# SBUF pools for the operand sums of the seven-product up-projection, regrouped and reordered

A Trainium2 kernel in Tile, reviewed for correctness before it was run.

## The reference

~~~python
import math
import jax, jax.numpy as jnp
from jax import lax
import numpy as np
D_MODEL = 1024
BATCH = 1
SEQ = 1024
DEPTH = 1
MLA_HEADS = 4
MLA_NOPE = 128
MLA_ROPE = 64
MLA_V = 128
Q_LORA = D_MODEL // 4
KV_LORA = D_MODEL // 8
MLA_QK = MLA_NOPE + MLA_ROPE
MLA_WIDTH = MLA_HEADS * MLA_V
DIFF_HEADS = 4
DIFF_D = 64
DIFF_V = 2 * DIFF_D
DIFF_QK_WIDTH = DIFF_HEADS * 2 * DIFF_D
DIFF_WIDTH = DIFF_HEADS * DIFF_V
MIX_WIDTH = MLA_WIDTH + DIFF_WIDTH
IN_WIDTH = Q_LORA + KV_LORA + MLA_ROPE + 2 * DIFF_QK_WIDTH + DIFF_WIDTH
SPLITS = (Q_LORA, Q_LORA + KV_LORA, Q_LORA + KV_LORA + MLA_ROPE,
          Q_LORA + KV_LORA + MLA_ROPE + DIFF_QK_WIDTH,
          Q_LORA + KV_LORA + MLA_ROPE + 2 * DIFF_QK_WIDTH)
D_FF = 4 * D_MODEL
N_BUCKETS = 32
MAX_DISTANCE = 128
ROPE_THETA = 10000.0
EPS = 1e-6
Q_BLOCK = 128
def _rmsnorm(x, w):
    x32 = x.astype(jnp.float32)
    y = x32 * lax.rsqrt(jnp.mean(x32 * x32, axis=-1, keepdims=True) + EPS)
    return (y * w.astype(jnp.float32)).astype(x.dtype)
def _rotate_half(x):
    x1, x2 = jnp.split(x, 2, axis=-1)
    return jnp.concatenate([-x2, x1], axis=-1)
def _rope_tables(seq, dtype):
    inv = ROPE_THETA ** (-jnp.arange(0, MLA_ROPE, 2, dtype=jnp.float32) / MLA_ROPE)
    ang = jnp.arange(seq, dtype=jnp.float32)[:, None] * inv[None, :]
    ang = jnp.concatenate([ang, ang], axis=-1)
    return jnp.cos(ang).astype(dtype), jnp.sin(ang).astype(dtype)
def _t5_bucket(rel):
    half = N_BUCKETS // 2
    ret = jnp.where(rel > 0, half, 0)
    n = jnp.abs(rel)
    max_exact = half // 2
    large = max_exact + (jnp.log(jnp.maximum(n, 1).astype(jnp.float32) / max_exact)
                         / math.log(MAX_DISTANCE / max_exact)
                         * (half - max_exact)).astype(jnp.int32)
    large = jnp.minimum(large, half - 1)
    return ret + jnp.where(n < max_exact, n, large)
def _query_blocks(q):
    b, s = q.shape[:2]
    qb = q.reshape((b, s // Q_BLOCK, Q_BLOCK) + q.shape[2:])
    return jnp.moveaxis(qb, 1, 0)
def _merge_blocks(o):
    o = jnp.moveaxis(o, 0, 1)
    return o.reshape((o.shape[0], o.shape[1] * o.shape[2]) + o.shape[3:])
def _mla_attention(q, k, v):
    scale = MLA_QK ** -0.5
    def one(qblk):
        s = jnp.einsum('bqhd,bkhd->bhqk', qblk, k).astype(jnp.float32) * scale
        p = jax.nn.softmax(s, axis=-1).astype(v.dtype)
        return jnp.einsum('bhqk,bkhd->bqhd', p, v)
    return _merge_blocks(lax.map(one, _query_blocks(q)))
def _diff_attention(q, k, v, rel_bias, lam):
    seq = q.shape[1]
    scale = DIFF_D ** -0.5
    kpos = jnp.arange(seq, dtype=jnp.int32)
    starts = jnp.arange(seq // Q_BLOCK, dtype=jnp.int32) * Q_BLOCK
    table = rel_bias.astype(jnp.float32)
    def one(args):
        qblk, start = args
        qpos = start + jnp.arange(Q_BLOCK, dtype=jnp.int32)
        bucket = _t5_bucket(kpos[None, :] - qpos[:, None])
        bias = jnp.moveaxis(table[bucket], -1, 0)
        s = jnp.einsum('bqhmd,bkhmd->bmhqk', qblk, k).astype(jnp.float32) * scale + bias
        p = jax.nn.softmax(s, axis=-1)
        a = p[:, 0] - lam * p[:, 1]
        return jnp.einsum('bhqk,bkhd->bqhd', a.astype(v.dtype), v)
    return _merge_blocks(lax.map(one, (_query_blocks(q), starts)))
def first_inputs(seed: int = 0) -> dict:
    key = jax.random.key(seed)
    ks = jax.random.split(key, 24)
    f32 = jnp.float32
    def w(k, shape, fan_in):
        return jax.random.normal(k, shape, f32) * fan_in ** -0.5
    def gain(k, shape):
        return 1.0 + 0.02 * jax.random.normal(k, shape, f32)
    L = DEPTH
    return {
        "x": jax.random.normal(ks[0], (BATCH, SEQ, D_MODEL), f32),
        "attn_norm_w": gain(ks[1], (L, D_MODEL)),
        "w_in": w(ks[2], (L, D_MODEL, IN_WIDTH), D_MODEL),
        "q_a_norm_w": gain(ks[3], (L, Q_LORA)),
        "w_uq": w(ks[4], (L, Q_LORA, MLA_HEADS * MLA_QK), Q_LORA),
        "kv_a_norm_w": gain(ks[5], (L, KV_LORA)),
        "w_ukv": w(ks[6], (L, KV_LORA, MLA_HEADS * (MLA_NOPE + MLA_V)), KV_LORA),
        "mla_q_norm_w": gain(ks[7], (L, MLA_QK)),
        "mla_k_norm_w": gain(ks[8], (L, MLA_QK)),
        "diff_q_norm_w": gain(ks[9], (L, DIFF_D)),
        "diff_k_norm_w": gain(ks[10], (L, DIFF_D)),
        "lambda_q1": 0.1 * jax.random.normal(ks[11], (L, DIFF_D), f32),
        "lambda_k1": 0.1 * jax.random.normal(ks[12], (L, DIFF_D), f32),
        "lambda_q2": 0.1 * jax.random.normal(ks[13], (L, DIFF_D), f32),
        "lambda_k2": 0.1 * jax.random.normal(ks[14], (L, DIFF_D), f32),
        "diff_out_norm_w": gain(ks[15], (L, DIFF_V)),
        "w_out": w(ks[16], (L, MIX_WIDTH, D_MODEL), MIX_WIDTH),
        "mlp_norm_w": gain(ks[17], (L, D_MODEL)),
        "w_up": w(ks[18], (L, D_MODEL, D_FF), D_MODEL),
        "w_down": w(ks[19], (L, D_FF, D_MODEL), D_FF),
        "rel_bias": 0.5 * jax.random.normal(ks[20], (N_BUCKETS, DIFF_HEADS), f32),
    }
def first_block(x, attn_norm_w, w_in, q_a_norm_w, w_uq, kv_a_norm_w, w_ukv,
              mla_q_norm_w, mla_k_norm_w, diff_q_norm_w, diff_k_norm_w,
              lambda_q1, lambda_k1, lambda_q2, lambda_k2, diff_out_norm_w,
              w_out, mlp_norm_w, w_up, w_down, rel_bias):
    b, s, _ = x.shape
    cos, sin = _rope_tables(s, x.dtype)
    for layer in range(DEPTH):
        lam_init = 0.8 - 0.6 * math.exp(-0.3 * layer)
        h = _rmsnorm(x, attn_norm_w[layer])
        proj = h @ w_in[layer]
        c_q, c_kv, k_rope, dq, dk, dv = jnp.split(proj, SPLITS, axis=-1)
        q = (_rmsnorm(c_q, q_a_norm_w[layer]) @ w_uq[layer]).reshape(b, s, MLA_HEADS, MLA_QK)
        q_nope, q_rope = q[..., :MLA_NOPE], q[..., MLA_NOPE:]
        q_rope = q_rope * cos[:, None, :] + _rotate_half(q_rope) * sin[:, None, :]
        kv = (_rmsnorm(c_kv, kv_a_norm_w[layer]) @ w_ukv[layer]).reshape(b, s, MLA_HEADS, MLA_NOPE + MLA_V)
        k_nope, v_mla = kv[..., :MLA_NOPE], kv[..., MLA_NOPE:]
        k_rope = k_rope * cos + _rotate_half(k_rope) * sin
        k_rope = jnp.broadcast_to(k_rope[:, :, None, :], (b, s, MLA_HEADS, MLA_ROPE))
        q_m = _rmsnorm(jnp.concatenate([q_nope, q_rope], axis=-1), mla_q_norm_w[layer])
        k_m = _rmsnorm(jnp.concatenate([k_nope, k_rope], axis=-1), mla_k_norm_w[layer])
        o_mla = _mla_attention(q_m, k_m, v_mla).reshape(b, s, MLA_WIDTH)
        dq = _rmsnorm(dq.reshape(b, s, DIFF_HEADS, 2, DIFF_D), diff_q_norm_w[layer])
        dk = _rmsnorm(dk.reshape(b, s, DIFF_HEADS, 2, DIFF_D), diff_k_norm_w[layer])
        dv = dv.reshape(b, s, DIFF_HEADS, DIFF_V)
        lam = (jnp.exp(jnp.sum(lambda_q1[layer].astype(jnp.float32) * lambda_k1[layer].astype(jnp.float32)))
               - jnp.exp(jnp.sum(lambda_q2[layer].astype(jnp.float32) * lambda_k2[layer].astype(jnp.float32)))
               + lam_init)
        o_d = _diff_attention(dq, dk, dv, rel_bias, lam)
        o_diff = (_rmsnorm(o_d, diff_out_norm_w[layer]) * (1.0 - lam_init)).reshape(b, s, DIFF_WIDTH)
        x = x + jnp.concatenate([o_mla, o_diff], axis=-1) @ w_out[layer]
        h = _rmsnorm(x, mlp_norm_w[layer])
        x = x + jnp.square(jax.nn.relu(h @ w_up[layer])) @ w_down[layer]
    return x
HEAD_DIM = 64
MIX_WIDTH_2 = D_MODEL
POOL_WIDTH = MIX_WIDTH_2 // 4
POOL_GROUPS = 4
POOL_GROUP_DIM = POOL_WIDTH // POOL_GROUPS
POOL_WINDOWS = (2, 4, 8, 16)
FOX_WIDTH = MIX_WIDTH_2 // 2
FOX_HEADS = FOX_WIDTH // HEAD_DIM
MEM_HEADS = 4
MEM_WIDTH = MEM_HEADS * HEAD_DIM
N_MEM = 256
SPLIT_SIZES = (POOL_WIDTH, POOL_WIDTH, FOX_WIDTH, FOX_WIDTH, FOX_WIDTH, FOX_HEADS, FOX_WIDTH, MEM_WIDTH, MEM_WIDTH)
IN_WIDTH_2 = sum(SPLIT_SIZES)
def rms_norm(x, g):
    xf = x.astype(jnp.float32)
    y = xf * lax.rsqrt(jnp.mean(xf * xf, axis=-1, keepdims=True) + EPS)
    return (y * g.astype(jnp.float32)).astype(x.dtype)
def split_cols(proj):
    parts, off = [], 0
    for w in SPLIT_SIZES:
        parts.append(proj[..., off:off + w])
        off += w
    return parts
def to_heads(t, n_heads):
    b, s, _ = t.shape
    return t.reshape(b, s, n_heads, HEAD_DIM).transpose(0, 2, 1, 3)
def from_heads(t):
    b, h, s, d = t.shape
    return t.transpose(0, 2, 1, 3).reshape(b, s, h * d)
def pool_mixer(u, w_pool, scale):
    b, s, _ = u.shape
    uf = u.reshape(b, s, POOL_GROUPS, POOL_GROUP_DIM).astype(jnp.float32)
    csum = jnp.cumsum(uf, axis=1)
    pos = jnp.arange(1, s + 1, dtype=jnp.float32)
    pooled = []
    for g, w in enumerate(POOL_WINDOWS):
        cg = csum[:, :, g]
        lag = jnp.pad(cg, ((0, 0), (w, 0), (0, 0)))[:, :s]
        count = jnp.minimum(pos, float(w))
        pooled.append((cg - lag) / count[None, :, None])
    pooled = jnp.stack(pooled, axis=2)
    d = (pooled - uf).astype(u.dtype)
    y = jnp.einsum('bsgc,gce->bsge', d, w_pool).reshape(b, s, POOL_WIDTH)
    return y * scale
def fox_attention(q, k, v, logf):
    b, h, s, dh = q.shape
    n_blocks = s // Q_BLOCK
    F = jnp.cumsum(logf.astype(jnp.float32), axis=-1)
    qb = q.reshape(b, h, n_blocks, Q_BLOCK, dh).transpose(2, 0, 1, 3, 4)
    Fb = F.reshape(b, h, n_blocks, Q_BLOCK).transpose(2, 0, 1, 3)
    pos_k = jnp.arange(s)
    scale = 1.0 / math.sqrt(dh)
    def block(args):
        qi, Fi, i = args
        logits = jnp.einsum('bhqd,bhkd->bhqk', qi, k).astype(jnp.float32) * scale
        logits = logits + Fi[..., None] - F[:, :, None, :]
        pos_q = i * Q_BLOCK + jnp.arange(Q_BLOCK)
        causal = pos_k[None, :] <= pos_q[:, None]
        logits = jnp.where(causal, logits, -1e30)
        p = jax.nn.softmax(logits, axis=-1)
        return jnp.einsum('bhqk,bhkd->bhqd', p.astype(v.dtype), v)
    out = lax.map(block, (qb, Fb, jnp.arange(n_blocks)))
    return out.transpose(1, 2, 0, 3, 4).reshape(b, h, s, dh)
def memory_attention(q, k, v):
    scale = 1.0 / math.sqrt(q.shape[-1])
    logits = jnp.einsum('bhqd,bhmd->bhqm', q, k).astype(jnp.float32) * scale
    p = jax.nn.softmax(logits, axis=-1)
    return jnp.einsum('bhqm,bhmd->bhqd', p.astype(v.dtype), v)
def second_inputs(seed: int = 0) -> dict:
    key = jax.random.key(seed)
    ks = jax.random.split(key, 16)
    f32 = jnp.float32
    x = jax.random.normal(ks[0], (BATCH, SEQ, D_MODEL), f32)
    mem = jax.random.normal(ks[1], (BATCH, N_MEM, D_MODEL), f32)
    norm_g = 1.0 + 0.02 * jax.random.normal(ks[2], (DEPTH, D_MODEL), f32)
    w_in = jax.random.normal(ks[3], (DEPTH, D_MODEL, IN_WIDTH_2), f32) * D_MODEL ** -0.5
    b_f = 1.0 + 4.0 * jax.random.uniform(ks[4], (DEPTH, FOX_HEADS), f32)
    w_pool = jax.random.normal(ks[5], (DEPTH, POOL_GROUPS, POOL_GROUP_DIM, POOL_GROUP_DIM), f32) * POOL_GROUP_DIM ** -0.5
    pool_scale = 1.0 + 0.02 * jax.random.normal(ks[6], (DEPTH, POOL_WIDTH), f32)
    fox_q_g = 1.0 + 0.02 * jax.random.normal(ks[7], (DEPTH, HEAD_DIM), f32)
    fox_k_g = 1.0 + 0.02 * jax.random.normal(ks[8], (DEPTH, HEAD_DIM), f32)
    mem_norm_g = 1.0 + 0.02 * jax.random.normal(ks[9], (DEPTH, D_MODEL), f32)
    w_mem_kv = jax.random.normal(ks[10], (DEPTH, D_MODEL, 2 * MEM_WIDTH), f32) * D_MODEL ** -0.5
    mem_q_g = 1.0 + 0.02 * jax.random.normal(ks[11], (DEPTH, HEAD_DIM), f32)
    mem_k_g = 1.0 + 0.02 * jax.random.normal(ks[12], (DEPTH, HEAD_DIM), f32)
    w_out = jax.random.normal(ks[13], (DEPTH, MIX_WIDTH_2, D_MODEL), f32) * MIX_WIDTH_2 ** -0.5
    return {"x": x, "mem": mem, "norm_g": norm_g, "w_in": w_in, "b_f": b_f,
            "w_pool": w_pool, "pool_scale": pool_scale, "fox_q_g": fox_q_g,
            "fox_k_g": fox_k_g, "mem_norm_g": mem_norm_g, "w_mem_kv": w_mem_kv,
            "mem_q_g": mem_q_g, "mem_k_g": mem_k_g, "w_out": w_out}
def second_block(x, mem, norm_g, w_in, b_f, w_pool, pool_scale, fox_q_g, fox_k_g,
              mem_norm_g, w_mem_kv, mem_q_g, mem_k_g, w_out):
    for l in range(DEPTH):
        h = rms_norm(x, norm_g[l])
        proj = jnp.einsum('bsd,de->bse', h, w_in[l])
        u_a, g_a, q_b, k_b, v_b, f_b, g_b, q_m, g_m = split_cols(proj)
        y_a = pool_mixer(u_a, w_pool[l], pool_scale[l])
        q = rms_norm(to_heads(q_b, FOX_HEADS), fox_q_g[l])
        k = rms_norm(to_heads(k_b, FOX_HEADS), fox_k_g[l])
        v = to_heads(v_b, FOX_HEADS)
        logf = jax.nn.log_sigmoid((f_b + b_f[l]).astype(jnp.float32)).transpose(0, 2, 1)
        y_b = from_heads(fox_attention(q, k, v, logf))
        mem_n = rms_norm(mem, mem_norm_g[l])
        kv = jnp.einsum('bmd,de->bme', mem_n, w_mem_kv[l])
        k_m = rms_norm(to_heads(kv[..., :MEM_WIDTH], MEM_HEADS), mem_k_g[l])
        v_m = to_heads(kv[..., MEM_WIDTH:], MEM_HEADS)
        q_mh = rms_norm(to_heads(q_m, MEM_HEADS), mem_q_g[l])
        y_m = from_heads(memory_attention(q_mh, k_m, v_m))
        mixed = jnp.concatenate([y_a * jax.nn.silu(g_a),
                                 y_b * jax.nn.silu(g_b),
                                 y_m * jax.nn.silu(g_m)], axis=-1)
        x = x + jnp.einsum('bse,ed->bsd', mixed, w_out[l])
    return x
def setup_inputs(seed=0):
    out = dict(first_inputs(seed))
    for name, value in second_inputs(seed + 1).items():
        if name != "x":
            out[name + "_2"] = value
    return out
def reference(
    x, attn_norm_w, w_in, q_a_norm_w, w_uq, kv_a_norm_w, w_ukv, mla_q_norm_w, mla_k_norm_w,
    diff_q_norm_w, diff_k_norm_w, lambda_q1, lambda_k1, lambda_q2, lambda_k2, diff_out_norm_w,
    w_out, mlp_norm_w, w_up, w_down, rel_bias, mem_2, norm_g_2, w_in_2, b_f_2, w_pool_2,
    pool_scale_2, fox_q_g_2, fox_k_g_2, mem_norm_g_2, w_mem_kv_2, mem_q_g_2, mem_k_g_2, w_out_2,
):
    x = first_block(
        x, attn_norm_w, w_in, q_a_norm_w, w_uq, kv_a_norm_w, w_ukv, mla_q_norm_w, mla_k_norm_w,
        diff_q_norm_w, diff_k_norm_w, lambda_q1, lambda_k1, lambda_q2, lambda_k2,
        diff_out_norm_w, w_out, mlp_norm_w, w_up, w_down, rel_bias,
    )
    return second_block(
        x, mem_2, norm_g_2, w_in_2, b_f_2, w_pool_2, pool_scale_2, fox_q_g_2, fox_k_g_2,
        mem_norm_g_2, w_mem_kv_2, mem_q_g_2, mem_k_g_2, w_out_2,
    )
_drawn_inputs = setup_inputs
def setup_inputs(seed=0):
    import zlib
    import numpy as np
    out = dict(_drawn_inputs(seed))
    spreads = {}
    factors = {'q_a_norm_w': 8.0,
     'kv_a_norm_w': 8.0,
     'mla_q_norm_w': 8.0,
     'mla_k_norm_w': 8.0,
     'diff_q_norm_w': 4.678,
     'diff_k_norm_w': 4.641,
     'lambda_k2': 2.771,
     'diff_out_norm_w': 5.084,
     'mlp_norm_w': 3.349,
     'mem_2': 2.961,
     'norm_g_2': 8.0,
     'pool_scale_2': 8.0,
     'fox_q_g_2': 8.0,
     'fox_k_g_2': 8.0,
     'mem_norm_g_2': 8.0,
     'w_mem_kv_2': 2.992,
     'mem_q_g_2': 8.0,
     'mem_k_g_2': 8.0}
    for name, (base, spread) in spreads.items():
        noise = np.random.default_rng([zlib.crc32(name.encode()), seed]).standard_normal(out[name].shape)
        drawn = base * np.exp(spread * noise) if base else spread * noise
        out[name] = __import__('jax').numpy.asarray(drawn.astype(out[name].dtype))
    for name, factor in factors.items():
        out[name] = (out[name] * factor).astype(out[name].dtype)
    return out
~~~

## The kernel before

This version passed the check below.

Parts that the change does not touch are left out, as marked.

~~~python
import math
from contextlib import ExitStack
import concourse.bass as bass
import concourse.tile as tile
from concourse import mybir
from concourse.bass import ts
from concourse.masks import make_identity
from concourse._compat import with_exitstack
F32 = mybir.dt.float32
FR = mybir.dt.float32r
BF16 = mybir.dt.bfloat16
AF = mybir.ActivationFunctionType
ALU = mybir.AluOpType
AX = mybir.AxisListType
PSUM = bass.MemoryType.PSUM
DRAM = bass.MemoryType.DRAM
P = 128
S = 1024
D = 1024
NT = S // P
KT = D // P
EPS = 1e-6
DB = 1
LAM_INIT = 0.8 - 0.6 * math.exp(0.0)
TW = 1920
PK_ATTN, PK_QA, PK_KVA = 0, 8, 10
PK_MQN, PK_MQR, PK_MKN, PK_MKR = 11, 12, 13, 14
PK_DQ, PK_DK, PK_DO = 15, 16, 17
PK_MLP, PK_NG2, PK_MEMN = 18, 26, 34
PK_POOL = 42
PK_FQ, PK_FK, PK_EQ, PK_EK, PK_FQX = 44, 45, 46, 47, 48
PK_BF, PK_LAM = 49, 57
PK_N = 57 + 256
# ... lines 34 to 39 left out
def two_block_kernel(ctx: ExitStack, tc: tile.TileContext, a: dict, out: bass.AP):
# ... lines 41 to 43 left out
    class Pool_:
        def __init__(self, name, side=None, space=None):
            self.stack = ExitStack()
            kw = {} if space is None else {"space": space}
            self.pool = self.stack.enter_context(tc.tile_pool(name=name, bufs=1, side=side, reuse_waits="tile", **kw))
        def __call__(self, tag, shape, dtype=F32, bufs=1):
            return self.pool.tile([P, *shape] if shape[0] != -1 else list(shape[1:]), dtype, tag=tag, name=tag, bufs=bufs)
# ... lines 51 to 65 left out
    dr = ctx.enter_context(tc.tile_pool(name="dr", bufs=1, space=DRAM))
# ... lines 67 to 74 left out
    def plo(dst, src, h):
        pool.tensor_tensor(out=dst, in0=src, in1=h.bitcast(F32), op=ALU.subtract)
    def mm3(ps, lh, ll, rh, rl, first, last, more=False):
        kw = {"skip_group_check": True} if more else {}
        pe.matmul(ps, lh, rh, start=first, stop=False, **kw)
        pe.matmul(ps, lh, rl, start=False, stop=False, **kw)
        pe.matmul(ps, ll, rh, start=False, stop=last, **kw)
# ... lines 82 to 95 left out
    MUL, ADD, SUB = ALU.mult, ALU.add, ALU.subtract
# ... lines 97 to 102 left out
    do_g = cp("do_g", [1])
    def col(i, n=1, p0=0, p1=P):
        return pk[p0:p1, i : i + n]
    mh_scr = dr.tile([8, P, S], F32, name="mh_scr")
    ml_scr = dr.tile([8, P, S], F32, name="ml_scr")
    mrq_scr = dr.tile([2, 2, 2 * P, S], F32, name="mrq_scr")
    mrk_scr = dr.tile([2, 2 * P, S], F32, name="mrk_scr")
    dq_scr = dr.tile([2, 4, 2 * P, S], F32, name="dq_scr")
    dk_scr = dr.tile([4, 2 * P, S], F32, name="dk_scr")
    v_scr = dr.tile([8, 2, S, P], F32, name="v_scr")
    t_scr = dr.tile([4, 2048], F32, name="t_scr")
    k_scr = dr.tile([4, P * 2049], F32, name="k_scr")
    fq_scr = dr.tile([4, 2 * P, S], F32, name="fq_scr")
    fl_scr = dr.tile([4, P, S], F32, name="fl_scr")
    fk_scr = dr.tile([4, 2 * P, S], F32, name="fk_scr")
    fv_scr = dr.tile([8, S, P], F32, name="fv_scr")
    eq_scr = dr.tile([2, 2 * P, S], F32, name="eq_scr")
    xT_scr = dr.tile([2, 32, S], F32, name="xT_scr")
    x_scr = dr.tile([S, D], F32, name="x_scr")
    x1_scr = dr.tile([S, D], F32, name="x1_scr")
    a_scr = {(n, g): dr.tile([4, P, 512], F32, name=f"a_{n}_{g}") for n in ("L11", "L12", "L22", "S1", "S2", "S3", "S4") for g in range(4)}
# ... lines 124 to 492 left out
    class Diff:
# ... lines 494 to 498 left out
            self.v = [kv("V", [NT, P], FR, bufs=2) for _ in range(2)]
            self.k = [kv("K", [S], FR, bufs=2) for _ in range(2)]
            for m in range(2):
                pool.dma_start(self.k[m], dk_scr[h, ts(m, P), :])
            load_v(self.v, v_scr[4 + h])
            self.bt = pdf("bt", [TW])
            sync.dma_start(self.bt, k_scr[h][0 : P * 2048].rearrange("(p m) -> p m", m=2048)[:, 127 : 127 + TW])
        def prep_q(self, c):
            self.q[c] = []
            for m in range(2):
                qs = [pdf("Q", [512], FR, bufs=8) for _ in range(2)]
                for u in range(2):
                    pool.dma_start(qs[u], dq_scr[u, self.h, ts(m, P), ts(c, 512)])
                self.q[c].append(qs)
        def scores(self, t):
            h, j = self.h, t % 2
            if j == 0:
                self.pt = (pdf("PTh", [NT, 256], FR), pdf("PTl", [NT, 256], FR))
                self.rs = sm("drs", [2], bufs=3)
            qs = ts(t % 4, P)
            pm = []
            s1 = sm("ds1", [1], bufs=3)
            sums = (self.rs[:, j : j + 1], s1)
            for m in range(2):
                s = ps("sc", [1024], bufs=2)
                for n in range(2):
                    sl = ts(n, 512)
                    qh, ql = self.q[t // 4][m]
                    pe.matmul(s[:, sl], qh[:, qs], self.k[m][:, sl], start=True, stop=False)
                    pe.matmul(s[:, sl], ql[:, qs], self.k[m][:, sl], start=False, stop=True)
                p = pdf(f"P{m}", [S], bufs=2)
                mx = sm(f"dmx{m}", [1], bufs=3)
                b0 = 896 - P * t
                dve.tensor_tensor_reduce(out=p, in0=s, in1=self.bt[:, b0 : b0 + S], scale=-1.0, scalar=3.0e38, op0=ADD, op1=ALU.min, accum_out=mx)
                act.activation(p, p, AF.Exp, bias=mx, scale=-1.0, accum_out=sums[m])
                pm.append(p)
            cc = sm("dcc", [1], bufs=3)
            dve.reciprocal(s1, s1)
            dve.scalar_tensor_tensor(out=cc, in0=sums[0], scalar=lam_n, in1=s1, op0=MUL, op1=MUL)
            if h == 3 and t >= 2:
                dve.scalar_tensor_tensor(out=pm[0], in0=pm[1], scalar=cc, in1=pm[0], op0=MUL, op1=ADD)
            else:
                act.activation(pm[1], pm[1], AF.Copy, scale=cc)
                pool.tensor_tensor(out=pm[0], in0=pm[0], in1=pm[1], op=ADD)
            pt, rs, v = self.pt, self.rs, self.v
            ot = []
            def values():
                ot.append(av(pdf, *v, *pt))
            def finish():
                po = back(ot[0])
                ss = sm("dss", [2], bufs=2)
                for i in range(2):
                    jk = pdf("jk", [P])
                    act.activation(jk, po[:, ts(i, P)], AF.Square, accum_out=ss[:, i : i + 1])
                e = sm("de", [2], bufs=2)
                dve.tensor_tensor(out=e, in0=rs, in1=rs, op=MUL)
                dve.scalar_tensor_tensor(out=e, in0=e, scalar=EPS * P, in1=ss, op0=MUL, op1=ADD)
                r = sm("dr", [2], bufs=2)
                rsqrt(sm, "dr", r, e, 2, const=math.sqrt(P))
                for i in range(2):
                    scal(o_t[t - 1 + i][:, 512 + P * h : 512 + P * (h + 1)], po[:, ts(i, P)], r[:, i : i + 1], MUL)
            return (lambda: pT(pm[0], *pt, j), values, finish) if j else (lambda: pT(pm[0], *pt, j),)
    def interleave(streams, ahead=4):
        plan = {}
        def at(slot, order, f):
            if f is not None:
                plan.setdefault(slot, []).append((order, len(plan.get(slot, [])), f))
        for s0, order, later, heads, *skips in streams:
            skips = skips[0] if skips else ()
            free = [s for s in range(s0, s0 + NT * len(heads) + len(skips)) if s not in skips]
            for k, hd in enumerate(heads):
                slots = free[NT * k : NT * (k + 1)]
                at(slots[0] - ahead, 0, hd.prep)
                pairs = getattr(hd, "pairs", range(NT // 2))
                for c in range(2):
                    at(slots[min(2 * n for n, pr in enumerate(pairs) if pr // 2 == c)] - 1, 1, lambda hd=hd, c=c: hd.prep_q(c))
                for n in range(NT):
                    def scores(hd=hd, t=2 * pairs[n // 2] + n % 2, slot=slots[n], later=later):
                        for (lag, o), f in zip(later, hd.scores(t)):
                            at(slot + lag, o, f)
                    at(slots[n], order, scores)
        slot = min(plan)
        while slot <= max(plan):
            done = set()
            while True:
                todo = [x for x in sorted(plan.get(slot, []), key=lambda x: x[:2]) if x[1] not in done]
                if not todo:
                    break
                done.add(todo[0][1])
                todo[0][2]()
            slot += 1
    B1, B2 = [0, 5.7, 1, 4, 3, 6], [1, 4.5, 2, 4, 3, 3.5]
    lt_ = lambda f: [(f[0], f[1]), (f[2], f[3]), (f[4], f[5])]
    interleave([(0, 5.5, lt_(B1), [MLA(h) for h in range(4)]), (6 - 0, 5.7, lt_(B2), [Diff(h) for h in range(4)], range(12, 12 + 0))], 3)
    sm.close()
    pdf.close()
    pde.close()
    pmx.close()
    pmp.close()
    pml.close()
    ps.close()
    def sub(out_, a_, b_, eng=None):
        (eng or dve).tensor_tensor(out=out_, in0=a_, in1=b_, op=SUB)
    HK = KT // 2
    pr = Pool_("pr", "right")
    ph = Pool_("ph", "right")
    T_ = {"R22": (ph("R22h", [HK, 512], FR), ph("R22l", [HK, 512], FR))}
    r1h, r1l = ph("r1h", [KT, 512], FR), ph("r1l", [KT, 512], FR)
    r1 = lambda k0: (r1h[:, k0 : k0 + HK], r1l[:, k0 : k0 + HK])
    T_["R11"], T_["R21"] = r1(0), r1(HK)
    NG = 16
    w_up, w_down = a["w_up"][0], a["w_down"][0]
    du = Pool_("du", "right")
    phr = Pool_("phr", "right")
    hraw = [phr(f"hraw{i}", [KT, 512]) for i in range(2)]
    t_raw = hraw[0][:, :HK], hraw[1][:, :HK], hraw[1][:, HK:], hraw[0][:, HK:]
    def norm(xn, sm, x1, junk=None):
        ss = sm("nss", [1], bufs=2)
        act.activation(xn if junk is None else junk, x1, AF.Square, accum_out=ss)
        scal(ss, ss, 1.0 / D, MUL, EPS, ADD)
        r = sm("nr", [1], bufs=2)
        rsqrt(sm, "nr", r, ss, 1)
        scal(xn, x1, r, MUL)
        return xn
    def load_w_out(ws, p, rp, w_ap, gain, kts=range(KT), bufs=2, w=D):
        for kt in kts:
            h = p(f"woh{kt}", [D], FR)
            l = p(f"wol{kt}", [D], FR)
            g = gain(kt)
            for n in range(D // w):
                r = rp("wor", [w], bufs=bufs)
                sync.dma_start(r, w_ap[ts(kt, P), ts(n, w)])
                hi(h[:, ts(n, w)], r, 1.0 if g is None else g)
                if g is None and 5 >> kt & 1:
                    plo(l[:, ts(n, w)], r, h[:, ts(n, w)])
                else:
                    lo(l[:, ts(n, w)], r, h[:, ts(n, w)], g)
            ws.append((h, l))
    cw = Pool_("cw")
    wo = []
    c0 = Pool_("c0")
    rp = Pool_("cr")
    load_w_out(wo, cw, rp, a["w_out"][0], lambda k: None if k < 4 else do_g, bufs=3, w=512)
    rp.close()
    cx = Pool_("cx")
    sm = Pool_("csm")
    pu = Pool_("dups", space=PSUM)
    ps = ps_pool("cps", ("hT",))
    ps.rest.close()
    ps_o, ps_l = Pool_("cpo", space=PSUM), Pool_("cpl", space=PSUM)
    oT, xns = [], []
    def turn_o(t):
        if t % 2:
            z = pr("R11", [2, KT, P], FR)
            oT.append((z[:, 0], z[:, 1]))
        else:
            oT.append(tuple(c0(x, [KT, P], FR) for x in ("mTh", "mTl")))
        to_T(ps_o("oT", [1024]), o_t[t], *oT[t], 0)
    def turn_h(t, prio=ExitStack):
        pst = ps("hT", [1024])
        for j in range(KT):
            pe.transpose(pst[:, ts(j, P)], xns[t][:, ts(j, P)], ident)
        with prio():
            _turn_h(t, pst)
    def _turn_h(t, pst):
        half, sl = t // 4, ts(t % 4, P)
        raw = hraw[half][:, :, sl]
        dve.tensor_tensor(out=raw, in0=pst.rearrange("p (j t) -> p j t", t=P), in1=bc(col(PK_MLP, 8), 2, P), op=MUL)
        if half == 0:
            hi(r1h[:, :, sl], raw)
            lo(r1l[:, :, sl], raw, r1h[:, :, sl])
        else:
            h, l = T_["R22"]
            hi(h[:, :, sl], raw[:, HK:])
            t1, t3, t2, t4 = (z[:, :, sl] for z in t_raw)
            sub(t1, t3, t1)
            lo(l[:, :, sl], raw[:, HK:], h[:, :, sl])
            sub(t3, t2, t3)
            sub(t2, t2, t1)
            sub(t4, t4, t2)
    def left(src):
        m = px_n[0]
        z = px(f"x{m % 6 if m < 14 else (m - 12) % NT}", [2, HK, P], FR)
        px_n[0] += 1
        hi(z[:, 0], src)
        lo(z[:, 1], src, z[:, 0])
        return z
    class Up:
        def __init__(self, g):
            self.g = g
            self.L = {}
        def load(self, i):
            g = self.g
            r = (du if i == 1 else du2)(f"ur{i}{g % 2}", [KT, P])
            (sync if g else pool).dma_start(r, w_up[:, ts(2 * g + i - 1, P)].rearrange("(k p) f -> p k f", p=P))
            for j in (1, 2):
                self.L[i, j] = r[:, HK * (j - 1) : HK * j]
        def P(self, n):
            L, g = self.L, self.g
            if n == 5:
                self.S1 = de("S1", [HK, P])
                dve.tensor_tensor(out=self.S1, in0=L[2, 1], in1=L[2, 2], op=ADD)
            elif n == 6:
                self.S2 = de("S2", [HK, P])
                sub(self.S2, self.S1, L[1, 1])
            elif n == 7:
                self.S3 = de("S3", [HK, P])
                sub(self.S3, L[1, 1], L[2, 1])
            elif n == 3:
                self.S4 = de("S4", [HK, P])
                sub(self.S4, L[1, 2], self.S2)
            src = {1: lambda: L[1, 1], 2: lambda: L[1, 2], 3: lambda: self.S4, 4: lambda: L[2, 2], 5: lambda: self.S1,
                   6: lambda: self.S2, 7: lambda: self.S3}[n]()
            z = left(src)
            rh, rl = T_[{1: "R11", 2: "R21", 3: "R22", 4: "T4", 5: "T1", 6: "T2", 7: "T3"}[n]]
            if n == 1:
                self.X = pu("X", [512], bufs=2)
            elif n == 2:
                self.Z = (ps if g > 1 else ps_z)("Z", [512], bufs=2)
            elif n == 5:
                self.Y = ps("Y", [512], bufs=2)
            pst = {1: "X", 6: "X", 7: "X", 4: "X", 5: "Y", 3: "Y", 2: "Z"}[n]
            pst = getattr(self, pst)
            for k in range(HK):
                mm3(pst, z[:, 0, k], z[:, 1, k], rh[:, k], rl[:, k], k == 0 and n in (1, 2, 5), k == HK - 1, n in (3, 4, 6, 7))
            if n == 1:
                self.p1 = de("p1", [512], bufs=2) if g > 1 else first["p1"][:, g]
                act.activation(self.p1, pst, AF.Copy)
            elif n == 2:
                self.a11 = self.out(self.p1, pst, "a11")
            elif n == 5:
                self.p5 = da("p5", [512])
                act.activation(self.p5, pst, AF.Copy)
            elif n == 6:
                self.u2 = da("u2", [512])
                act.activation(self.u2, pst, AF.Copy)
            elif n == 7:
                self.a22 = self.out(self.p5, pst, "a22")
                self.spill(self.a22, "L22")
            elif n == 3:
                a12 = self.out(self.u2, pst, "a12")
                s3 = da("s3", [512])
                sub(s3, self.a11, a12)
                self.spill(s3, "S3")
                dve.tensor_tensor(out=a12, in0=a12, in1=self.a22, op=ADD)
                self.spill(a12, "S1")
                self.s2 = da("s2", [512])
                sub(self.s2, a12, self.a11)
                self.spill(self.s2, "S2")
            elif n == 4:
                a21 = self.out(None, pst, "a21")
                self.spill(a21, "L12")
                s4 = da("s4", [512])
                sub(s4, a21, self.s2)
                self.spill(s4, "S4")
        def out(self, sb, pst, name):
            z = first[name][:, self.g] if name in first and self.g < 2 else da(name, [512], bufs=2)
            if sb is None:
                act.activation(z, pst, AF.Relu)
            else:
                dve.tensor_tensor(out=z, in0=sb, in1=pst, op=ADD)
                act.activation(z, z, AF.Relu)
            act.activation(z, z, AF.Square)
            if name == "a11":
                self.spill(z, "L11")
            return z
        def spill(self, z, name):
            pool.dma_start(a_scr[name, self.g // 4][self.g % 4], z)
    def up(seq):
        for g, n in seq:
            if g not in ups:
                ups[g] = Up(g)
                ups[g].load(1)
                ups[g].load(2)
            ups[g].P(n)
    px_n = [0]
    ups = {0: Up(0), 1: Up(1)}
    for u in ups.values():
        u.load(1)
    turn_o(0)
    for t in range(NT):
        if t + 1 < NT:
            turn_o(t + 1)
        x1 = px(f"x{t}", [D])
        pool.dma_start(x1, x_in[ts(t, P), :])
        mh, ml = oT[t]
        for n in range(2):
            pst = ps_l("lin", [512], bufs=2)
            for k in range(KT):
                mm3(pst, mh[:, k, :], ml[:, k, :], wo[k][0][:, ts(n, 512)], wo[k][1][:, ts(n, 512)], k == 0, k == KT - 1)
                if t and n == 1 and k == 3:
                    turn_h(t - 1)
            dve.tensor_tensor(out=x1[:, ts(n, 512)], in0=pst, in1=x1[:, ts(n, 512)], op=ADD)
        pool.dma_start(x1_scr[ts(t, P), :], x1)
        xn = cx("xn", [D], bufs=1) if t < NT - 1 else c0("mTh", [KT, P]).rearrange("p k t -> p (k t)")
        with tc.high_priority():
            xns.append(norm(xn, sm, x1))
    ps_l.close()
    ps_o.close()
    ps_z = Pool_("dpz", space=PSUM)
    first = {n: px(f"x{i}", [2, 512]) for n, i in (("p1", 6), ("a11", 7))}
    up([(0, 1), (0, 2), (1, 1)])
    turn_h(NT - 1, tc.high_priority)
    up([(1, 2)])
    ps_z.close()
    ps.pools[0][1].close()
    sm.close()
    cx.close()
    c0.close()
    cw.close()
    du2 = Pool_("du2")
    dt = Pool_("dt")
    ps = ps_pool("dps")
    for name in ("T1", "T2", "T3", "T4"):
        T_[name] = dt(f"{name}h", [HK, 512], FR), dt(f"{name}l", [HK, 512], FR)
    def split_h(name, raw, sl):
        h, l = T_[name]
        hi(h[:, :, sl], raw[:, :, sl])
        lo(l[:, :, sl], raw[:, :, sl], h[:, :, sl])
    seven = (1, 2, 5, 6, 7, 3, 4)
    for g in range(2):
        ups[g].load(2)
    for n, i in ((1, 0), (2, 2), (3, 1), (4, 3)):
        for t in range(4):
            split_h(f"T{n}", t_raw[i], ts(t, P))
    phr.close()
    de = Pool_("de")
    da = Pool_("da", "right")
    up([(0, 5), (1, 5)] + [(0, n) for n in seven[3:]] + [(1, n) for n in seven[3:]])
    for g in range(2, NG):
        up([(g, n) for n in seven])
    ps.close()
    da.close()
    de.close()
    dt.close()
    du2.close()
    du.close()
    ph.close()
    phr = Pool_("phw", "right")
    dd = Pool_("dd")
    dd1 = Pool_("dd1")
    acc_p = Pool_("dacc")
    sm = Pool_("dsm")
    ps = ps_pool("dps2")
    r12 = [phr(x, [4, 512]) for x in ("R12", "R22", "T1", "T2")]
    R0 = {(1, 2): r12[0], (2, 2): r12[1], (1, 1): pr("R11", [4, 512]), (2, 1): phr("R21", [4, 512])}
    x1_t = [None] * NT
    g_t = []
    acc = {n: [acc_p(f"acc{n}_{i}", [512]) for i in range(4)] for n in (1, 5, 6)}
    def norm2(t, junk):
        with tc.high_priority():
            norm(x1_t[t], sm, x1_t[t], junk)
    def turn2(t, pst):
        for n in range(2):
            j = slice(4 * n, 4 * n + 4)
            to_T(pst(), x1_t[t][:, ts(n, 512)], h3h[:, j], h3l[:, j], t, 4)
    def spill2(t, n):
        pool.dma_start(x_scr[ts(t, P), ts(n, 512)], x1_t[t][:, ts(n, 512)])
    def pair(tag, src):
        h, l = ((dd1 if tag == "W1" else dd)(f"{tag}{x}", [4, 512], FR) for x in "hl")
        hi(h, src)
        lo(l, src, h)
        return h, l
    names = {1: "L11", 2: "L12", 3: "S4", 4: "L22", 5: "S1", 6: "S2", 7: "S3"}
    x22 = {}
    lastg = 4096 // 1024 - 1
    for g in range(lastg + 1):
        R = {} if g else R0
        for j in (1, 2) if g else ():
            for l in (1, 2):
                R[j, l] = (pr if j == l == 1 else phr)(f"R{j}{l}", [4, 512])
        def load_R(j, l):
            src = w_down[ts(g, 1024), ts(l - 1, 512)].rearrange("(q u p) d -> u p q d", u=2, p=P)
            sync.dma_start(R[j, l], src[j - 1])
        for m, n in enumerate((1, 2, 5, 6, 3, 7, 4)):
            sa = phr("sa", [4, 512], bufs=2)
            if n < 3:
                load_R(n, 1)
            sync.dma_start(sa, a_scr[names[n], g].rearrange("q p t -> p q t"))
            if n == 1:
                w = R[1, 1]
                if g:
                    load_R(1, 2)
            elif n == 2:
                w = R[2, 1]
                load_R(2, 2)
                if g == 0:
                    load_R(1, 2)
                    for t in range(NT):
                        x1_t[t] = px(f"x{t}", [D])
                    for t in range(4):
                        pool.dma_start(x1_t[t][:, 0:512], x1_scr[ts(t, P), 0:512])
                    for t in range(4):
                        pool.dma_start(x1_t[t][:, 512:1024], x1_scr[ts(t, P), 512:1024])
                    for t in range(4, NT):
                        pool.dma_start(x1_t[t][:, 0:512], x1_scr[ts(t, P), 0:512])
            elif n == 5:
                w = t1 = phr("T1", [4, 512]) if g else r12[2]
                sub(t1, R[1, 2], R[1, 1])
            elif n == 6:
                w = t2 = phr("T2", [4, 512]) if g else r12[3]
                sub(t2, R[2, 2], t1)
            elif n == 7:
                w = R[1, 2]
                sub(w, R[2, 2], R[1, 2])
            elif n == 3:
                w = R[2, 2]
            else:
                w = R[2, 1]
                sub(w, t2, R[2, 1])
            with tc.high_priority() if g == 0 and n == 1 else ExitStack():
                wh, wl = pair(f"W{(7 * g + m) % 3}", w)
                ah, al = pair(f"A{(7 * g + m) % 2}", sa)
            for i in range(4):
                pst = ps("dn", [512], bufs=4)
                for q in range(4):
                    mm3(pst, ah[:, q, ts(i, P)], al[:, q, ts(i, P)], wh[:, q], wl[:, q], q == 0, q == 3)
                if n in acc:
                    z = acc[n][i]
                else:
                    z = x1_t[i + 4 * (n in (4, 7))][:, ts(int(n in (3, 7)), 512)]
                if g == 0 and n in (1, 5, 6, 7):
                    act.activation(z, pst, AF.Copy)
                    continue
                dve.tensor_tensor(out=z, in0=z, in1=pst, op=SUB if n == 4 else ADD)
                if g < lastg:
                    continue
                x1i, x2i = x1_t[i], x1_t[4 + i]
                c11, c12, c21, c22 = x1i[:, 0:512], x1i[:, 512:1024], x2i[:, 0:512], x2i[:, 512:1024]
                def add(z, y):
                    dve.tensor_tensor(out=z, in0=z, in1=y, op=ADD)
                if n == 1:
                    add(c11, z)
                    add(acc[6][i], z)
                    x22[i] = acc_p(f"acc1_{i}", [512])
                    sync.dma_start(x22[i], x1_scr[ts(4 + i, P), 512:1024])
                elif n == 2:
                    spill2(i, 0)
                elif n == 5:
                    add(c12, z)
                    add(z, x22[i])
                elif n == 6:
                    add(c12, z)
                    add(c22, z)
                elif n == 3:
                    spill2(i, 1)
                    norm2(i, ps("jk", [D]))
                elif n == 7:
                    add(c21, z)
                    add(c22, acc[5][i])
                    spill2(4 + i, 1)
                elif n == 4:
                    if i == 0:
                        phr.close()
                        pr.close()
                        ph = Pool_("ph3", "right")
                        h3h, h3l = ph("hTh", [KT, S], FR), ph("hTl", [KT, S], FR)
                    spill2(4 + i, 0)
                    norm2(4 + i, ps("jk", [D]))
                    turn2(i, lambda: pu("X", [512], bufs=2))
                    g_t.append(px(f"x{i}", [D]))
    ps.close()
    pu.close()
    sm.close()
    acc_p.close()
    dd1.close()
    dd.close()
    py = Pool_("py")
    ctx.callback(py.close)
    aTh = py("aTh", [2, S], FR)
    aTl = py("aTl", [2, S], FR)
    ekh, ekl = py("ekh", [4, 256], FR), py("ekl", [4, 256], FR)
    ev = [py(f"ev{t}", [4, 2, 64], FR) for t in range(2)]
    tri, ones = g_t[0][:, 768:896], g_t[0][:, 896:1024]
    ii = g_t[1][:, 768:832]
    identb, cmask = g_t[1][:, 832:896].bitcast(BF16), g_t[1][:, 896:960].bitcast(BF16)
    pool.dma_start(ii, a["c_ii"])
    w2 = a["w_in_2"][0]
    g2 = lambda k: col(PK_NG2 + k)
    wp = Pool_("ewp", "right")
    WR = 5
    parts = [(w2, ((512, 512),)), (w2, ((1024, 512),)), (w2, ((2048, 8), (2568, 256))), (a["w_mem_kv_2"][0], ((0, 512),)),
             (w2, ((0, 512),)), (w2, ((2056, 512),)), (w2, ((1536, 512),)), (w2, ((2824, 256),))]
    raws = []
    def load_part():
        if len(raws) < len(parts):
            raws.append(load_raw(wp, *parts[len(raws)], bufs=WR))
    def part_w(i, gain=g2):
        return split_w(wp, raws[i], gain, 9)
    load_part()
    gp_ = Pool_("egp", "right")
    sm = Pool_("esm", "right")
    ps = ps_pool("eps", ("qkT", "cum", "cuT"))
    def lin():
        return ps("lin", [512], bufs=4 + 0)
    def h64(ap):
        return ap.rearrange("p (h d) -> p h d", d=64)
    ep = Pool_("ep1")
    mem0 = [[gp_(x, [512], FR, bufs=2) for _ in range(2)] for x in ("ge", "gy")]
    cm_f = ep("cm", [P])
    pool.dma_start(cm_f, a["c_cmask"])
    pool.dma_start(tri, a["c_tri"])
    pool.memset(ones, 1.0)
    pool.tensor_copy(identb, ident)
    pool.tensor_copy(cmask, cm_f)
    def head_norm(ep, pst, c0, nh, tag, r0=None):
        n = nh * 64
        sq = ep("hsq", [512 if nh > 4 else 256])
        act.activation(sq[:, :n], pst[:, c0 : c0 + n], AF.Square)
        ss = sm(f"{tag}ss", [nh], bufs=2)
        dve.tensor_reduce(out=ss, in_=h64(sq[:, :n]), axis=AX.X, op=ADD)
        if r0 is not None:
            scal(ss, ss, r0, MUL, r0, MUL)
        scal(ss, ss, 1.0 / 64, MUL, EPS, ADD)
        r = sm(f"{tag}r", [nh], bufs=2)
        rsqrt(sm, f"{tag}r", r, ss, nh, mul=r0)
        return r
    def spill_T(ep, st, n, gain, scrs, t):
        pt = ps("qkT", [512], bufs=2)
        for j in range(n):
            pe.transpose(pt[:, ts(j, P)], st[:, ts(j, P)], ident)
        th, tl = ep("sTh", [512], FR, bufs=2), ep("sTl", [512], FR, bufs=2)
        w = n * P
        hi(th[:, :w], pt[:, :w], gain)
        lo(tl[:, :w], pt[:, :w], th[:, :w], gain)
        for z, dsts in zip((th, tl), scrs):
            z = z[:, :w].rearrange("p (h t) -> p h t", t=P)
            for scr, us in dsts:
                put2(scr, z, t, us)
    memT, rms = [], []
    def load_mem(t):
        hs, ls = [], []
        for n in range(2):
            r = wp("wr", [512], bufs=WR)
            sync.dma_start(r.rearrange("p (k t) -> p k t", t=P), a["memT"][512 * n : 512 * (n + 1), ts(t, P)].rearrange("(k p) t -> p k t", p=P))
            h = ep(f"memTh{n}", [512], FR) if t else mem0[0][n]
# ... lines 1035 to 1071 left out
    for t in range(NT):
# ... lines 1073 to 1077 left out
        L = sm("fL", [8], bufs=2)
# ... lines 1079 to 1141 left out
    PAD = 16
# ... lines 1143 to 1401 left out
def _host(inputs):
# ... lines 1403 to 1410 left out
    for i, j, name in ((PK_MQN, PK_MQR, "mla_q_norm_w"), (PK_MKN, PK_MKR, "mla_k_norm_w")):
        pk[:, i] = f[name][0][:128]
        pk[:, j] = np.tile(f[name][0][128:], 2)
    pk[:, PK_DQ] = np.tile(f["diff_q_norm_w"][0], 2)
    pk[:, PK_DK] = np.tile(f["diff_k_norm_w"][0], 2)
# ... lines 1416 to 1420 left out
    for i, name in ((PK_FQ, "fox_q_g_2"), (PK_FK, "fox_k_g_2"), (PK_EQ, "mem_q_g_2")):
        pk[:, i] = np.tile(f[name][0], 2)
# ... lines 1423 to 1449 left out
_INS = ["x", "w_in", "w_uq", "w_ukv", "w_out", "w_up", "w_down", "rel_bias", "mem_2", "w_in_2", "w_pool_2", "w_mem_kv_2",
        "w_out_2", "pk", "c_cos", "c_sin", "c_onehot", "c_tri", "c_pfix", "c_cmask", "c_ii", "xT", "memT"]
def kernel(**inputs):
# ... lines 1453 to 1457 left out
    for name in _INS:
        v = f[name]
        arrays[f"in_{name}_dram"] = v
        args[name] = nc.dram_tensor(f"in_{name}_dram", v.shape, mybir.dt.from_np(v.dtype), kind="ExternalInput").ap()
    out = nc.dram_tensor("out_0_dram", (1, S, D), F32, kind="ExternalOutput").ap()
# ... lines 1463 to 1467 left out
~~~

## The change

The up-projection forms each output group from seven products, and four of them use sums S1 to S4 of the weight blocks. The change replaces the single pool `de` by two small pools opened right after `cw` closes, so that these sums no longer live in space opened only after `phr` closes. S4 takes over the slot of S1, which is dead by the time S4 is formed, and this saves 2 KiB per partition. The staging tile `p1` moves to its own pool `dp`, and the closes are reordered to match the new nesting.

~~~diff
--- before.py
+++ after.py
@@ -695,18 +695,18 @@
                 self.L[i, j] = r[:, HK * (j - 1) : HK * j]
         def P(self, n):
             L, g = self.L, self.g
             if n == 5:
-                self.S1 = de("S1", [HK, P])
+                self.S1 = de[1, 4]("S1", [HK, P])
                 dve.tensor_tensor(out=self.S1, in0=L[2, 1], in1=L[2, 2], op=ADD)
             elif n == 6:
-                self.S2 = de("S2", [HK, P])
+                self.S2 = de[2, 3]("S2", [HK, P])
                 sub(self.S2, self.S1, L[1, 1])
             elif n == 7:
-                self.S3 = de("S3", [HK, P])
+                self.S3 = de[2, 3]("S3", [HK, P])
                 sub(self.S3, L[1, 1], L[2, 1])
             elif n == 3:
-                self.S4 = de("S4", [HK, P])
+                self.S4 = de[1, 4]("S1", [HK, P])
                 sub(self.S4, L[1, 2], self.S2)
             src = {1: lambda: L[1, 1], 2: lambda: L[1, 2], 3: lambda: self.S4, 4: lambda: L[2, 2], 5: lambda: self.S1,
                    6: lambda: self.S2, 7: lambda: self.S3}[n]()
             z = left(src)
@@ -721,9 +721,9 @@
             pst = getattr(self, pst)
             for k in range(HK):
                 mm3(pst, z[:, 0, k], z[:, 1, k], rh[:, k], rl[:, k], k == 0 and n in (1, 2, 5), k == HK - 1, n in (3, 4, 6, 7))
             if n == 1:
-                self.p1 = de("p1", [512], bufs=2) if g > 1 else first["p1"][:, g]
+                self.p1 = dp("p1", [512], bufs=2) if g > 1 else first["p1"][:, g]
                 act.activation(self.p1, pst, AF.Copy)
             elif n == 2:
                 self.a11 = self.out(self.p1, pst, "a11")
             elif n == 5:
@@ -805,10 +805,11 @@
     sm.close()
     cx.close()
     c0.close()
     cw.close()
+    dt = Pool_("dt")
+    de = {(2, 3): Pool_("de0"), (1, 4): Pool_("de1")}
     du2 = Pool_("du2")
-    dt = Pool_("dt")
     ps = ps_pool("dps")
     for name in ("T1", "T2", "T3", "T4"):
         T_[name] = dt(f"{name}h", [HK, 512], FR), dt(f"{name}l", [HK, 512], FR)
     def split_h(name, raw, sl):
@@ -821,18 +822,20 @@
     for n, i in ((1, 0), (2, 2), (3, 1), (4, 3)):
         for t in range(4):
             split_h(f"T{n}", t_raw[i], ts(t, P))
     phr.close()
-    de = Pool_("de")
+    dp = Pool_("dp")
     da = Pool_("da", "right")
     up([(0, 5), (1, 5)] + [(0, n) for n in seven[3:]] + [(1, n) for n in seven[3:]])
     for g in range(2, NG):
         up([(g, n) for n in seven])
     ps.close()
     da.close()
-    de.close()
+    dp.close()
+    du2.close()
+    de[1, 4].close()
+    de[2, 3].close()
     dt.close()
-    du2.close()
     du.close()
     ph.close()
     phr = Pool_("phw", "right")
     dd = Pool_("dd")
~~~

## The check

The check is the build for the chip, then a run in the instruction-level simulator with its race detector on. The run must end, and the outputs must be finite and agree with the reference within bounds. The ways it can end:

A. it passes
B. a data race: two accesses to the same memory (SBUF, PSUM or DRAM) that nothing orders, a PSUM bank conflict among them
C. a semaphore race: a wait that different increments can meet, or an increment or clear that is not ordered with a wait and can change what the wait sees
D. deadlock or hang: instructions wait on each other for ever, whether the build finds the cycle, the simulator stops, or the run times out
E. NaN or inf turns up in an output or on the way
F. wrong values: finite, but they differ from the reference by more than the check allows
G. a read of memory that was never written or still holds another tile's data, or an access out of bounds
H. the build refuses the kernel: no space, an operand or instruction that the hardware rules do not allow, or a check of the builder such as low-precision accumulation
I. the chip stops the program with an error

## The review, before the run

**Pool nesting.** The left side now opens `dt`, `de0`, `de1`, `du2`, `dp`. It closes `dp`, `du2`, `de[1, 4]`, `de[2, 3]`, `dt`, which is the exact reverse. `da` and `phr` are on the right and keep their order. `dp` is used only for `g > 1`, after it is opened, because groups 0 and 1 take `first["p1"]`. `de` is first indexed at product 5, after both pools exist. These are safe.

**Space.** The sums now coexist with `hraw`.
- Left: `dt` has eight 8 KiB tiles (64), the sums take 6 and `du2` takes 8, so 78 KiB.
- Right: `pr` 8, `ph` 48, `du` 8 and `phr` 32, so 96 KiB.
- The eight 4 KiB `px` tiles add 32, for a total of 206 KiB plus `pk` and small constants.

The SBUF page of the Trainium skill gives about 208 KiB usable on trn2. This is tight but appears to fit, and it explains why S4 was folded into S1. The constants in the omitted lines leave some doubt.

**Shapes and arithmetic.** S1 and S4 are both `[HK, P]` float32, so the shared tag needs no resizing. The formulas, the product order and the `mm3` start flags are untouched. PSUM use is untouched.

**Steady state, `g >= 2`.** The order is 1, 2, 5, 6, 7, 3, 4. S1 is written at 5, then read by `left` and by `sub(self.S2, self.S1, L[1, 1])` at 6. S4 is written at 3 and read by `left`. The next group's S1 waits only for that read, so one slot is enough.

**First two groups.** These do not run in that order. The call is `up([(0, 5), (1, 5)] + [(0, n) for n in seven[3:]] + [(1, n) for n in seven[3:]])`, where `seven[3:]` is 6, 7, 3, 4. Every sum tag has `bufs=1`, the default in `Pool_.__call__`.

The first writes to tag "S1" in code order are now S1(0), S1(1), S4(0), S4(1). For tag "S2" they are S2(0), S2(1). A slot is given at first write, in that order within a tag, and a tile is released only after all its accessors.

1. S1(0) is written, then read by `left` and by the S2(0) subtraction. The S2 slot is empty, so that subtraction runs and S1(0) is released.
2. S1(1) takes the S1 slot. Its last reader is the subtraction that writes S2(1), at (1, 6).
3. S2(1) needs the single S2 slot, held by S2(0). The last reader of S2(0) is `sub(self.S4, L[1, 2], self.S2)` at (0, 3).
4. That subtraction writes S4(0), which now needs the single S1 slot, held by S1(1).

So S4(0) waits for the release of S1(1), which waits for the write of S2(1). That write waits for the release of S2(0), which waits for the write of S4(0). This is a closed cycle. Reordering cannot break it, because S1(1) precedes S4(0) and S2(0) precedes S2(1) in their tags, and the other edges are data reads.

**Why the earlier version did not stop here.** S4 had its own tag with an empty slot. S4(0) could run, release S2(0), and let S2(1) and then S1(1) go. Moving S1(1) behind the S2(0) subtraction was enough.

**Other suspicions.** Races are unlikely, since Tile orders slot reuse and no manual semaphore changed. S3 keeps its own tag. Its readers are only the `left` calls, which take `px` slots in the same order as before. Stale reads would require slots to be handed over before release, which does not happen.

The least trusted place is the shared tag in `self.S4 = de[1, 4]("S1", [HK, P])` under the interleaved start of groups 0 and 1. The slot cycle should be reported when the kernel is built. An out-of-space refusal is the only likely failure that could come earlier.

Chances: A 4%, B 1%, C 1%, D 86%, E 0.5%, F 1%, G 1%, H 5%, I 0.5%.

Forecast: D

## The result

The version deadlocked.

~~~text
DeadlockException: Deadlock detected!
Tile ur10_8221 (needed by I-8222, InstDMACopy from kernel.py::693) is waiting for a slot of tag 'ur10' (without tag= or offset=, a tile's tag is its name) of pool 'du' (bufs=1); all of that tag's slots are held by ur10_7068.
Tile ur11_8376 (needed by I-8377, InstDMACopy from kernel.py::693) is waiting for a slot of tag 'ur11' (without tag= or offset=, a tile's tag is its name) of pool 'du' (bufs=1); all of that tag's slots are held by ur11_7070.
Tile R11_10926 (needed by I-10931, InstDMACopy from kernel.py::875) is waiting for a slot of tag 'R11' (without tag= or offset=, a tile's tag is its name) of pool 'pr' (bufs=1); all of that tag's slots are held by R11_10422.
Tile S1_8078 (needed by I-8079, InstTensorTensor from kernel.py::601) is waiting for a slot of tag 'S1' (without tag= or offset=, a tile's tag is its name) of pool 'de1' (bufs=1); all of that tag's slots are held by S1_8017.
Tile ur20_8533 (needed by I-8534, InstDMACopy from kernel.py::693) is waiting for a slot of tag 'ur20' (without tag= or offset=, a tile's tag is its name) of pool 'du2' (bufs=1); all of that tag's slots are held by ur20_8223.
Tile S2_8129 (needed by I-8130, InstTensorTensor from kernel.py::601) is waiting for a slot of tag 'S2' (without tag= or offset=, a tile's tag is its name) of pool 'de0' (bufs=1); all of that tag's slots are held by S2_8037.
Tile ur21_8688 (needed by I-8689, InstDMACopy from kernel.py::693) is waiting for a slot of tag 'ur21' (without tag= or offset=, a tile's tag is its name) of pool 'du2' (bufs=1); all of that tag's slots are held by ur21_8378.
If the tiles on a line above must be live at the same time, raise bufs= for their tag or give some of them another tag.
  line 1466, in kernel: with tile.TileContext(nc, schedule_with_timeline_sim=True) as tc:
~~~

## The repair

A later version passed the same check. Against the failing version:

~~~diff
--- before.py
+++ after.py
@@ -699,19 +699,19 @@
                 self.S1 = de[1, 4]("S1", [HK, P])
                 dve.tensor_tensor(out=self.S1, in0=L[2, 1], in1=L[2, 2], op=ADD)
             elif n == 6:
                 self.S2 = de[2, 3]("S2", [HK, P])
                 sub(self.S2, self.S1, L[1, 1])
             elif n == 7:
                 self.S3 = de[2, 3]("S3", [HK, P])
                 sub(self.S3, L[1, 1], L[2, 1])
             elif n == 3:
-                self.S4 = de[1, 4]("S1", [HK, P])
+                self.S4 = de[2, 3]("S3", [HK, P])
                 sub(self.S4, L[1, 2], self.S2)
             src = {1: lambda: L[1, 1], 2: lambda: L[1, 2], 3: lambda: self.S4, 4: lambda: L[2, 2], 5: lambda: self.S1,
                    6: lambda: self.S2, 7: lambda: self.S3}[n]()
             z = left(src)
             rh, rl = T_[{1: "R11", 2: "R21", 3: "R22", 4: "T4", 5: "T1", 6: "T2", 7: "T3"}[n]]
             if n == 1:
                 self.X = pu("X", [512], bufs=2)
             elif n == 2:
                 self.Z = (ps if g > 1 else ps_z)("Z", [512], bufs=2)
~~~

## Why

**The fault.** One line creates it: `self.S4 = de[1, 4]("S1", [HK, P])`. It puts S4 in the single slot of tag "S1". The call that makes this fatal is unchanged: `up([(0, 5), (1, 5)] + [(0, n) for n in seven[3:]] + [(1, n) for n in seven[3:]])`, where `seven[3:]` is 6, 7, 3, 4.

In code order the sums of groups 0 and 1 are first written as S1(0), S1(1), S2(0), S3(0), S4(0), S2(1), S3(1), S4(1). Each tag has `bufs=1`.

**Matching the message.** Tile numbers rise in code order. The four sum tiles named are S1_8017, S2_8037, S1_8078 and S2_8129.
- All four precede ur10_8221. That is the next "ur10" tile after group 0's ur10_7068, so it is group 2's load. The four therefore belong to groups 0 and 1.
- S1_8078 is written from line 601. Counting down from `class Diff` at line 493, 601 is the body of `sub`. S1 itself is written by `dve.tensor_tensor` inside `P`, at line 700. So S1_8078 is an S4.
- It comes before a second S2 tile, so it is S4(0). Hence S1_8017 is S1(1), S2_8037 is S2(0) and S2_8129 is S2(1).

**The cycle.**
1. Holder S1(1) is written early, at (1, 5), once `left` and the subtraction that writes S2(0) have read S1(0). Waiter S4(0) comes later, at (0, 3), and needs that slot.
2. S1(1) is released only after its last reader, `sub(self.S2, self.S1, L[1, 1])` at (1, 6). That comes after S4(0) in code, and it writes S2(1).
3. S2(1) needs the slot held by S2(0), written earlier at (0, 6).
4. The last reader of S2(0) is `sub(self.S4, L[1, 2], self.S2)` at (0, 3), the waiter of step 1.

A later tile can be waiting on an earlier one harmlessly. Here the earlier holder S1(1) needs code that lies after the waiter, and that code needs the waiter.

**The other lines of the message** are consequences. ur10_7068 and ur11_7070 hold the first weight blocks of groups 0 and 1. `L[1, 2]` of group 0 is still to be read by S4(0), and group 1's block by S2(1) and S4(1). ur20_8223 and ur21_8378 belong to groups 2 and 3, so the second blocks of groups 0 and 1 were already released; neither S2 nor S4 reads them. R11 is a down-projection tile, much later in the code. The message does not state what blocks its holder.

**The repair** changes one line: S4 becomes `de[2, 3]("S3", [HK, P])`. The only reader of S3 is `left`, within product 7 of the same group, which precedes product 3. For its slot, S4(0) then waits only for reads that depend on no later sum. Once written, it lets S2(0) go, then S2(1) runs and S1(1) is released. For its slot, S3(1) waits only for S4(0) to be read by its `left`. This removes the cycle; it does not merely hide it. The footprint stays at three 2 KiB slots.

The pool reordering, `dp` for `p1`, and the new order of closes are all kept in the version that passed. They have nothing to do with the deadlock. That pass also shows this footprint fits.

Giving "S1" `bufs=2` would also break the cycle, but it takes 2 KiB more, and the 206 KiB counted above plus `pk` and the small constants do not leave that much; moving (1, 5) after (0, 3) should also break it; neither was run.

## On a chip

No program reaches the chip, because the deadlock is found while the build schedules, on leaving the `TileContext`. The wait is a true cycle in the code rather than an excess of caution, and the Trainium skill's page "Debugging Trainium Hangs" names an unsatisfiable set of dependencies as a cause of hangs. No chip run is shown.

## The review in hindsight

The review was right in both the letter and the cycle. The deciding step was to leave the steady state, where it had found one slot enough, and list the first writes per tag for the special start: "S1(0), S1(1), S4(0), S4(1)". From there its four steps name the same holders and waiters that the tool printed: S1_8017 against S1_8078, and S2_8037 against S2_8129.

It also explained why the earlier version escaped: S4 then had a slot of its own, so S2(0) could be released. And it noted that the readers of S3 "are only the `left` calls", which is the property the repair uses, though it did not propose that slot.

Its space estimate was marked as uncertain, and the passing repair with the same footprint closes that point. No real flaw is found.

## What to carry to other kernels

When two short-lived tiles are merged into one tag to save space, list the first writes of that tag in code order for every calling sequence, including a prologue that interleaves two trips. A merge that is safe in the steady state can close a cycle when the next trip's tile is written between the two. For each holder, find its readers and ask whether any of them needs, directly or through other tiles, a slot that the waiter must free. A safer partner is a tile whose only readers come right after its write, in the same trip, and depend on no later tile.
